# A change to a kernel

A Trainium2 kernel in raw Bass. Each change is traced through the code before it is run; then its result is given, and at the end why.

## The inputs

From the reference program:

~~~python
D_MODEL = 1024
BATCH = 1
SEQ = 256
DEPTH = 2
DEC_BATCH = 1
DEC_SEQ = 32
PAST_LEN = 256
CHUNK = 64
Q_BLOCK = 128
A_HEADS = 8
A_KV_HEADS = 2
A_HEAD_DIM = 64
IDX_HEADS = 8
IDX_DIM = 64
TOPK_MAX = 256
B_HEADS = 4
B_KEY_DIM = 128
B_VAL_DIM = 128
CONV_WIDTH = 4
D_FF = 2816
N_EXPERTS = 8
TOP_K = 2
D_FF_EXPERT = 3584
LN_EPS = 1e-5
RMS_EPS = 1e-6
DEEPNORM_ALPHA = (2 * DEPTH) ** 0.25
DEEPNORM_BETA = (8 * DEPTH) ** -0.25
A_Q = A_HEADS * A_HEAD_DIM
A_KV = A_KV_HEADS * A_HEAD_DIM
B_QK = B_HEADS * B_KEY_DIM
B_V = B_HEADS * B_VAL_DIM
B_CONV_CH = 2 * B_QK + B_V
SPLIT_WIDTHS = (A_Q, A_KV, A_KV, IDX_HEADS * IDX_DIM, IDX_DIM, IDX_HEADS,
                B_CONV_CH, B_HEADS, B_HEADS, B_V, 2 * D_MODEL)
SPLIT_POINTS = tuple(int(s) for s in np.cumsum(SPLIT_WIDTHS)[:-1])
D_IN = int(sum(SPLIT_WIDTHS))
N_DENSE = (DEPTH + 1) // 2
N_MOE = DEPTH // 2
ALIBI_SLOPES = tuple(2.0 ** (-8.0 * (h + 1) / A_HEADS) for h in range(A_HEADS))
~~~

The reference program's inputs, by name, type and shape:

~~~text
x_prompt: float32 [1, 256, 1024]
x_sample: float32 [1, 32, 1024]
cache_k: float32 [2, 1, 256, 2, 64]
cache_v: float32 [2, 1, 256, 2, 64]
cache_idx_k: float32 [2, 1, 256, 64]
state_conv: float32 [2, 1, 3, 1536]
state_gdn: float32 [2, 1, 4, 128, 128]
ln_in_g: float32 [1024]
ln_in_b: float32 [1024]
w_in: float32 [2, 1024, 5456]
conv_w: float32 [2, 4, 1536]
a_log: float32 [2, 4]
dt_bias: float32 [2, 4]
gnorm_g: float32 [2, 128]
w_oa: float32 [2, 512, 1024]
w_ob: float32 [2, 512, 1024]
w_out: float32 [2, 1024, 1024]
ln1_g: float32 [2, 1024]
ln1_b: float32 [2, 1024]
ln2_g: float32 [2, 1024]
ln2_b: float32 [2, 1024]
ffn_w1: float32 [1, 1024, 2816]
ffn_w3: float32 [1, 1024, 2816]
ffn_w2: float32 [1, 2816, 1024]
moe_router: float32 [1, 1024, 8]
moe_w1: float32 [1, 8, 1024, 3584]
moe_w3: float32 [1, 8, 1024, 3584]
moe_w2: float32 [1, 8, 3584, 1024]
~~~

## The kernel

This version passes the check below. Parts that the changes do not touch are left out, as marked.

~~~python
from contextlib import ExitStack
import concourse.bass as bass
from concourse import mybir
F32 = mybir.dt.float32
F32R = mybir.dt.float32r
I32 = mybir.dt.int32
U32 = mybir.dt.uint32
ALU = mybir.AluOpType
ACT = mybir.ActivationFunctionType
AX = mybir.AxisListType
P = 128
D = 1024
KD = D // P
SEQ, DEC, PAST = 256, 32, 256
T = SEQ + DEC
TILES = [(0, 128), (128, 128), (256, DEC)]
NT = len(TILES)
DEPTH = 2
CHUNK = 64
A_HEADS, A_KV, HD = 8, 2, 64
# ... lines 21 to 29 left out
O_KA = O_QA + A_HEADS * HD
O_VA = O_KA + A_KV * HD
O_QI = O_VA + A_KV * HD
O_KI = O_QI + IH * HD
O_WI = O_KI + HD
# ... lines 35 to 39 left out
K_CACHE = SEQ
K_SMP = SEQ + PAST
NK = SEQ + PAST + DEC
KEYS = [(0, SEQ), (0, SEQ), (K_CACHE, PAST + DEC)]
NSEL = [min(256, s // 4) for _, s in KEYS]
VT = [[0, 1], [0, 1], [2, 3, 4]]
CI = (CW - 1) + SEQ + (CW - 1) + DEC
CO = CI - (CW - 1)
C_SMP = SEQ + CW - 1
# ... lines 49 to 56 left out
def program(nc, A, OUT, upto=99):
    ctx = ExitStack()
    with ctx:
        def sb(name, shape, dt=F32):
            return ctx.enter_context(nc.sbuf_tensor(name, shape, dt))
        def sem(name):
            return ctx.enter_context(nc.semaphore(name))
        ps = [ctx.enter_context(nc.psum_tensor(f"ps{b}", [P, 512], F32)) for b in range(8)]
# ... lines 65 to 77 left out
        ident = sb("ident", [P, P])
# ... lines 79 to 85 left out
        before = sb("before", [P, P])
# ... lines 87 to 89 left out
        adm = sb("adm", [P, 2, SEQ])
# ... lines 91 to 100 left out
        cT, arena, zT, slopes, distr, identr, away, slopes4, identr4, itmp, _, oaT, obT = layout(
            ("cT", [P, CT, CO]), ("arena", [P, ARENA]), ("zT", [P, B_HEADS, T]),
            ("slopes", [P, A_HEADS, P], F32R),
# ... lines 104 to 106 left out
            ("pad", [P, OAB0 - CT * CO - B_HEADS * T - ARENA - A_HEADS * P - (2 * NT + 1) * (PAST + DEC) - 4 * P]), ("oaT", [P, 4, T]), ("obT", [P, 4, T]))
# ... lines 108 to 152 left out
        ar = Area()
        qaT = ar(4, SEQ)
        qaS = ar(4 * DEC)
        kT = ar(NK)
        kiT = ar(NK)
        qiT = ar(4, SEQ)
        qiS = ar(4 * DEC)
        wabT = ar(T)
        vtok = ar(5, A_KV * HD)
        cin = ar(CT, CI)
        vT = ar(T)
        ktok = ar(2, A_KV * HD)
        kitok = ar(2, 2 * HD)
        crow = ar(CCH)
        cw = ar(CT, 8)
        last = ar(CT, 6)
        SMAX = PAST + DEC
        RELU0 = ar.at
        relu01 = ar(2 * IH, SEQ)
        probT = arena[:, RELU0 + IH * SEQ:RELU0 + 2 * IH * SEQ]
# ... lines 173 to 183 stand in the diff
        rden = ar(NT, A_HEADS)
        wis = ar(NT, IH)
        STORED0 = ARENA - T - NT * (A_KV + 1) * HD
        assert ar.at <= STORED0, (ar.at, STORED0)
        ar.at = STORED0
        knew = ar(NT, A_KV * HD)
        inew = ar(NT, HD)
# ... lines 191 to 204 left out
        def project_units(l):
# ... lines 206 to 212 left out
            for k in (0, 4):
                v = slot(len(units), (4, 512)).rearrange("p k (c a x) -> p k c a x", a=2, x=HD)
                unit(*[(v[:, q, :, a, :], w[:, k + q, O_QA + 256 * a:O_QA + 256 * a + 256]
                        .rearrange("p (c x) -> p c x", x=HD)) for q in range(4) for a in range(2)])
# ... lines 217 to 225 left out
        def merge_units(l):
# ... lines 227 to 236 left out
            for j in range(4):
# ... lines 238 to 240 left out
                unit(*[(v[HD * a:HD * a + HD, 0:4, :], A["w_oa"][l][256 * a:256 * a + 256, c:c + 256].rearrange("(q d) n -> d q n", d=HD))
# ... lines 242 to 312 left out
        def split_high(act, n, experts=0):
# ... lines 314 to 318 left out
            nc.scalar.activation(wh[:, k % WS, :], ring[:, s:s + SLOT], ACT.Copy).then_inc(hi_ready, 1)
# ... lines 320 to 344 left out
        def pair_high(act, l, j):
            n = pair_unit(l, j)
            have(act, n)
            act.wait_ge(unit_used, n + 2 - RING)
            w, h, _ = pair_slots(l, j)
            nc.scalar.activation(h, w, ACT.Copy).then_inc(ph_ready, 1)
# ... lines 351 to 356 left out
        def pair_low(dve, l, j):
            dve.wait_ge(ph_ready, N_PAIR * l + j + 1)
            w, h, r = pair_slots(l, j)
            nc.vector.tensor_tensor(r, w, h.bitcast(F32), ALU.subtract).then_inc(pl_ready, 1)
# ... lines 361 to 364 left out
        def inputs_high(act, at, pairs):
            for j, (x, h, _) in enumerate(pairs):
                nc.scalar.activation(h, x, ACT.Copy).then_inc(x_high, 1)
# ... lines 368 to 393 left out
        with nc.Block() as block:
# ... lines 395 to 404 left out
            def _(pool):
                c = chain(pool, "pool")
                c.link(nc.gpsimd.memset(ident[:], 0.0))
                c.link(nc.gpsimd.affine_select(out=ident[:], in_=ident[:], compare_op=ALU.not_equal, fill=1.0, base=0,
# ... lines 409 to 416 left out
            def _(pe):
                pe.wait_ge(const_ready, 1)
                pe.wait_ge(ln_in, 160)
                nc.tensor.transpose(ps[0][:, 0:80], lnrow, ident[0:80, 0:80]).then_inc(ln_turned, 1)
# ... lines 421 to 428 left out
        def masks(pool):
# ... lines 430 to 445 left out
            for a in range(0, P, CHUNK):
                s = slice(a, a + CHUNK)
                c.link(nc.gpsimd.memset(cumU[s, s], 1.0))
                c.link(nc.gpsimd.memset(blk[s, s], 1.0))
            for i in range(2):
                for half in range(2):
                    k0 = (2 * i + half + 1) * CHUNK
                    if k0 < SEQ:
                        c.link(nc.gpsimd.memset(adm[half * CHUNK:half * CHUNK + CHUNK, i, k0:SEQ], NEG))
# ... lines 455 to 476 left out
            c(nc.gpsimd.tensor_copy(d16[0:CHUNK, CHUNK:P], ident[0:CHUNK, 0:CHUNK]))
            c.link(nc.gpsimd.tensor_copy(d16[CHUNK:P, CHUNK:P], ident[CHUNK:P, CHUNK:P]))
# ... lines 479 to 485 left out
        def norm(call, j, g_vec=None, b_vec=None, final=False):
            gb = gb_all
            with nc.Block() as block:
# ... lines 489 to 541 left out
                def _(pe):
                    idle_products(0 if final else 0)
                    for k in range(0 if final else KD):
                        for i, (t0, n) in enumerate(TILES):
                            if k == 0:
                                pe.wait_ge(hat_ready, i + 1)
                            ins = nc.tensor.transpose(ps[k][:, t0:t0 + P], resid[:, i, P * k:P * k + P], ident[:])
# ... lines 549 to 556 left out
        def idle_products(times):
            for _ in range(times):
                nc.tensor.matmul(ps[7][:], ident[:], ident[:].unsqueeze(1).to_broadcast([P, 4, P]), start=True, stop=True)
# ... lines 560 to 576 left out
        def moments(act, q):
# ... lines 578 to 580 left out
            nc.scalar.activation(mean, ps[S][:, 0:T], ACT.Copy, scale=1.0 / D).then_inc(nst_ready, 1)
# ... lines 582 to 625 left out
        def gates_out(act, l, q0, q1):
            for q in range(q0, q1):
# ... lines 628 to 635 left out
                if q % 2 == 0 and GATE_PAIR + q // 2 + 2 < N_PAIR:
                    pair_high(act, l, GATE_PAIR + q // 2 + 2)
# ... lines 638 to 641 left out
        it_done, it_read, pen_ready, away_ready = (sem("it_done"), sem("it_read"), sem("pen_ready"),
                                                   sem("away_ready"))
        wi_turned, wi_ready, twin_ready, wmix_ready = sem("wi_turned"), sem("wi_ready"), sem("twin_ready"), sem("wmix_ready")
        sum_done, sum_read = sem("sum_done"), sem("sum_read")
        prm_in, sm_dve, sm_act, g_ready = sem("prm_in"), sem("sm_dve"), sem("sm_act"), sem("g_ready")
        sq_ready, conv_stored = sem("sq_ready"), sem("conv_stored")
# ... lines 648 to 654 stand in the diff
        gtri = [arena[:, GTRI0 + H4 * BD * i:GTRI0 + H4 * BD * (i + 1)].rearrange("p (h t) -> p h t", h=H4) for i in range(NT)]
        sm = Area(dsm)
        prm = sm(2, H4)
        gn = sm(2)
        sp_ = sm(3, NT * H4).rearrange("p a (i h) -> p a i h", i=NT)
        lb, gv, nG, beta, eT, bE, vbf, kbGf, sq_, ssw, s2, rr = [sm(NT, H4) for _ in range(12)]
# ... lines 661 to 667 left out
        P_KI, P_QI, P_QA, P_KA, P_VA, P_CV, P_Z = 0, 1, 5, 9, 10, 11, 23
# ... lines 669 to 671 left out
        LG0 = [0, 4, 8]
        LGN = 10
# ... lines 674 to 676 left out
        def front(l):
            u0 = first["project", l]
            def turn_bank(k):
                return ps[3 + (k % 4 if k < 10 else k % 2)][:, :]
            def logit_bank(i, g):
                return ps[5 + (LG0[i] + g) % 2][:, :]
            def probT_view(ck, h0, h1):
                return probT[:, A_HEADS * P * ck + P * h0:A_HEADS * P * ck + P * h1]
            def probT2_view(ck, j):
                return probT[:, P * (2 * ck + j):P * (2 * ck + j) + P]
            def old_inputs(eng):
# ... lines 688 to 690 left out
                eng.dma_start(vtok[:, 2:4, :], A["cache_v"][l, 0].rearrange("(i p) g d -> p i (g d)", p=P)).then_inc(mix_in, 16)
                for a in range(2):
                    eng.dma_start(kitok[:, :, HD * a:HD * a + HD], A["cache_idx_k"][l, 0].rearrange("(i p) d -> p i d", p=P)
# ... lines 694 to 696 left out
            with nc.Block() as block:
                @block.sync
                def _(sp):
# ... lines 700 to 703 left out
                    for name, src, w in (("k", knew, 2 * HD), ("v", None, 2 * HD), ("idx_k", inew, HD)):
# ... lines 705 to 707 left out
                        main = vtok[:, 0:2, :] if src is None else src[:, 0:2, :]
                        tail = vtok[0:DEC, 4, :] if src is None else src[0:DEC, 2, :]
# ... lines 710 to 717 left out
                def _(pool):
# ... lines 719 to 723 left out
                    c.link(nc.gpsimd.tensor_copy(identr[:], ident[:]))
                    for h in range(A_HEADS):
                        c.link(nc.gpsimd.tensor_scalar(slopes[:, h, :], ident[:], 2.0 ** -(h + 1), None, ALU.mult))
                    for q in range(4):
                        c.link(nc.gpsimd.tensor_copy(identr4[0:DEC, DEC * q:DEC * q + DEC], ident[0:DEC, 0:DEC]))
                        for j in range(2):
                            c.link(nc.gpsimd.tensor_scalar(slopes4[0:DEC, j, DEC * q:DEC * q + DEC], ident[0:DEC, 0:DEC],
# ... lines 731 to 738 left out
                    for i, (t0, n) in enumerate(TILES):
                        nc.gpsimd.tensor_tensor(gtri[i][0:n, :, 0:n], cumU[0:n, 0:n].unsqueeze(1).to_broadcast([n, H4, n]),
                                                gv[0:n, i, :].unsqueeze(2).to_broadcast([n, H4, n]), ALU.mult)
                    keep(c, "pool")
                @block.tensor
                def _(pe):
# ... lines 745 to 784 left out
                    def conv_product(j):
                        split_product(P_CV + j, j // 2, j % 2)
# ... lines 787 to 793 left out
                    def indexer(i):
                        t0 = TILES[i][0]
                        for g in range(0, GROUPS[i], 2):
# ... lines 797 to 799 left out
                            for x in range(2):
                                for a in range(2):
                                    h = I_HEADS[2 * (g + a) + x]
                                    r = slice(HD * a, HD * a + HD)
                                    assert h % 2 == a
                                    ins = nc.tensor.matmul(turn_bank(k + a)[:, SEQ * x:SEQ * x + SEQ], qiT[r, h // 2, t0:t0 + P],
                                                           kiT[r, 0:SEQ], start=True, stop=True)
                                    if x == 1:
                                        ins.then_inc(it_done, 1)
                    def indexer_sample():
# ... lines 810 to 812 left out
                        for a in range(2):
                            r = slice(HD * a, HD * a + HD)
                            nc.tensor.matmul(turn_bank(k + a)[:, 0:SMAX], qiS[r, :], kiT[r, K_CACHE:NK], start=True, stop=True
                                             ).then_inc(it_done, 1)
                    def score_sample():
                        pe.wait_ge(wmix_ready, l + 1)
                        pe.wait_ge(it_read, l * NTURN + TURN0["I", 2] + 2)
                        for a in range(2):
                            ins = nc.tensor.matmul(ps[6][0:DEC, 0:SMAX], wmix[:, a, :], relu2[:, a, :], start=(a == 0), stop=(a == 1))
                        ins.then_inc(sum_done, 1)
                    def logits(i, g):
# ... lines 824 to 826 left out
                        q = LG0[i] + g
                        if q >= 2:
                            pe.wait_ge(exp_done, LGN * l + q)
                        for x in range(2):
                            cols = slice(SEQ * x, SEQ * x + SEQ)
                            for a in range(2):
                                h = L_HEADS[2 * (g + a) + x]
                                r = slice(HD * a, HD * a + HD)
                                assert h // 4 == a
                                nc.tensor.matmul(logit_bank(i, g + a)[:, cols], qaT[r, h % 4, t0:t0 + P], kT[r, 0:SEQ],
                                                 start=True, stop=False)
                            for a in range(2):
                                h = L_HEADS[2 * (g + a) + x]
                                b = logit_bank(i, g + a)[:, cols]
                                nc.tensor.matmul(b, slopes[:, h, :], distr[:, i, 0:SEQ], start=False, stop=False)
                                ins = nc.tensor.matmul(b, identr[:], away[:, i, 0:SEQ], start=False, stop=True)
                                if x == 1:
                                    ins.then_inc(lg_done, 1)
                    def logits_sample():
                        pe.wait_ge(away_ready, l * NT + 3)
                        pe.wait_ge(exp_done, LGN * l + LG0[2])
                        for j in range(2):
                            r = slice(HD * j, HD * j + HD)
                            nc.tensor.matmul(logit_bank(2, j)[:, 0:SMAX], qaS[r, :], kT[r, K_CACHE:NK], start=True, stop=False)
                        for j in range(2):
                            b = logit_bank(2, j)[:, 0:SMAX]
# ... lines 853 to 868 stand in the diff
                            for ck in ((0, 1), (2,))[g]:
                                kc = min(P, SMAX - P * ck)
                                for j in range(2):
                                    x = P * (2 * (ck % 2) + j)
                                    ins = nc.tensor.transpose(turn_bank(k)[0:kc, x:x + P], prob2[:, j, P * ck:P * ck + kc], ident[:])
                            ins.then_inc(it_done, 1)
                    def values(i):
# ... lines 876 to 903 stand in the diff
                    for k in range(KD):
                        if l:
                            pe.wait_ge(h_ready, KD + k + 1)
                        ins = rel.mm(ps[0][0:80, 0:T], sw[:, k, :], hT[:, k, :], start=(k == 0), stop=(k == KD - 1))
                    ins.then_inc(pj_done, 1)
# ... lines 909 to 911 left out
                    for i, (t0, n) in enumerate(TILES):
                        ins = nc.tensor.transpose(ps[5][0:n, 16 * i:16 * i + 16], wabT[HD:80, t0:t0 + n], ident[HD:80, HD:80])
                    ins.then_inc(wi_turned, 1)
                    pe.wait_ge(mix_in, 96 * (l + 1))
                    for j in range(CT):
                        ins = nc.tensor.transpose(ps[7][:, 8 * j:8 * j + 7], crow[0:7, P * j:P * j + P], ident[0:7, 0:7])
                    for i in range(2):
                        nc.tensor.transpose(ps[6][:, P * i:P * i + P], ktok[:, i, :], ident[:])
                    for i in range(2):
                        ins = nc.tensor.transpose(ps[6][:, 256 + P * i:256 + P * i + P], kitok[:, i, :], ident[:])
# ... lines 922 to 943 left out
                    conv_product(0)
# ... lines 945 to 947 left out
                    for i, (t0, n) in enumerate(TILES):
                        nc.tensor.transpose(ps[7][0:n, P * i:P * i + P], vT[:, t0:t0 + n], ident[:])
                    for i, (t0, n) in enumerate(TILES):
                        k0 = t0 if i < 2 else K_SMP
                        nc.tensor.transpose(ps[5][0:n, P * i:P * i + P], kT[:, k0:k0 + n], ident[:])
                    for i, (t0, n) in enumerate(TILES):
                        k0 = t0 if i < 2 else K_SMP
                        ins = nc.tensor.transpose(ps[6][0:n, HD * i:HD * i + HD], kiT[0:HD, k0:k0 + n], ident[0:HD, 0:HD])
                    ins.then_inc(new_turned, 1)
                    conv_product(1)
                    conv_product(2)
                    conv_product(3)
                    pe.wait_ge(new_evac, 3 * (l + 1))
                    pe.wait_ge(pen_ready, l + 1)
                    logits(0, 0)
# ... lines 963 to 986 stand in the diff
                        ins = nc.tensor.matmul(ps[6][0:8, 0:CO], sel[:, h, :], sq[:, h, :], start=(h == 0), stop=(h == 2 * H4 - 1))
                    ins.then_inc(sums_done, 1)
                    z_product(1)
                    pe.wait_ge(sums_read, l + 1)
                    for i, (t0, n) in enumerate(TILES):
                        ins = nc.tensor.transpose(ps[7][0:n, 8 * i:8 * i + 8], sst[0:8, CCOL[i]:CCOL[i] + n], ident[0:8, 0:8])
# ... lines 993 to 995 left out
                    for g in range(3):
                        for j in range(4):
                            ins = nc.tensor.transpose(ps[3 + g][0:6, P * j:P * j + P], last[:, 4 * g + j, :], ident[:])
# ... lines 999 to 1001 left out
                def _(act):
# ... lines 1003 to 1009 left out
                    def parted(dst, src, at, smp):
                        nc.scalar.activation(dst[:, at:at + SEQ], src[:, 0:SEQ], ACT.Copy)
                        return nc.scalar.activation(dst[:, smp:smp + DEC], src[:, SEQ:T], ACT.Copy)
                    def evac(m):
                        act.wait_ge(pj_done, N_CH * l + m + 1)
                        src = ps[m % 3][:, 0:T]
                        if m == P_KI:
                            parted(kiT[0:HD], src[0:HD], 0, K_SMP)
                            ins = nc.scalar.activation(wabT[HD:80, :], src[HD:80], ACT.Copy)
                        elif m < P_QA:
                            c = m - P_QI
                            nc.scalar.activation(qiT[:, c, :], src[:, 0:SEQ], ACT.Copy)
                            ins = nc.scalar.activation(qiS[:, DEC * c:DEC * c + DEC], src[:, SEQ:T], ACT.Copy)
                        elif m < P_KA:
                            c = m - P_QA
                            nc.scalar.activation(qaT[:, c, :], src[:, 0:SEQ], ACT.Copy, scale=HD ** -0.5)
                            ins = nc.scalar.activation(qaS[:, DEC * c:DEC * c + DEC], src[:, SEQ:T], ACT.Copy, scale=HD ** -0.5)
                        elif m == P_KA:
                            ins = parted(kT, src, 0, K_SMP)
                        elif m == P_VA:
                            ins = nc.scalar.activation(vT, src, ACT.Copy)
                        elif m < P_Z:
                            ins = parted(cin[:, m - P_CV, :], src, CW - 1, 2 * (CW - 1) + SEQ)
                        else:
                            ins = nc.scalar.activation(zT[:, m - P_Z, :], src, ACT.Silu)
                        ins.then_inc(pj_evac, 1)
# ... lines 1036 to 1042 left out
                    def relus(i):
                        for g in range(4):
                            k = TURN0["I", i] + g
                            act.wait_ge(it_done, l * NTURN + k + 1)
                            nc.scalar.activation(relu01[:, IH * i + 2 * g:IH * i + 2 * g + 2, :].rearrange("p h s -> p (h s)"),
                                                 turn_bank(k), ACT.Relu).then_inc(it_read, 1)
                    def relus_sample():
                        for a in range(2):
                            k = TURN0["I", 2] + a
                            act.wait_ge(it_done, l * NTURN + k + 1)
                            nc.scalar.activation(relu2[:, a, :], turn_bank(k)[:, 0:SMAX], ACT.Relu).then_inc(it_read, 1)
                    def exps(i, g0, g1):
                        for g in range(g0, g1):
                            act.wait_ge(mx_ready, LGN * l + LG0[i] + g + 1)
                            for x in range(2):
                                h = L_HEADS[2 * g + x]
                                ins = nc.scalar.activation(prob[:, h, 0:SEQ], logit_bank(i, g)[:, SEQ * x:SEQ * x + SEQ], ACT.Exp,
                                                           bias=nmx[:, i, h:h + 1], accum_out=den[:, i, h:h + 1])
                            ins.then_inc(exp_done, 1)
                    def exps_sample():
                        for j in range(2):
                            act.wait_ge(mx_ready, LGN * l + LG0[2] + j + 1)
                            nc.scalar.activation(prob2[:, j, :], logit_bank(2, j)[:, 0:SMAX], ACT.Exp, bias=nmx[:, 2, j:j + 1],
                                                 accum_out=den[:, 2, j:j + 1]).then_inc(exp_done, 1)
                    def turned(i):
# ... lines 1068 to 1074 stand in the diff
                            k = TURN0["T", 2] + g
                            act.wait_ge(it_done, l * NTURN + k + 1)
                            kc, w = (P, 4 * P) if g == 0 else (DEC, 2 * P)
                            nc.scalar.activation(probT[0:kc, 4 * P * g:4 * P * g + w], turn_bank(k)[0:kc, 0:w], ACT.Copy
# ... lines 1079 to 1085 stand in the diff
                        act.wait_ge(new_turned, l + 1)
                        nc.scalar.activation(vtok[:, 0:2, :], ps[7][:, 0:256].rearrange("p (i c) -> p i c", i=2), ACT.Copy)
                        nc.scalar.activation(vtok[0:DEC, 4, :], ps[7][0:DEC, 256:384], ACT.Copy).then_inc(new_evac, 1)
                        nc.scalar.activation(knew[:, 0:2, :], ps[5][:, 0:256].rearrange("p (i c) -> p i c", i=2), ACT.Copy)
                        nc.scalar.activation(knew[0:DEC, 2, :], ps[5][0:DEC, 256:384], ACT.Copy).then_inc(new_evac, 1)
                        nc.scalar.activation(inew[:, 0:2, :], ps[6][:, 0:128].rearrange("p (i c) -> p i c", i=2), ACT.Copy)
                        nc.scalar.activation(inew[0:DEC, 2, :], ps[6][0:DEC, 128:192], ACT.Copy).then_inc(new_evac, 1)
                    evac(P_KI)
                    evac(P_QI)
                    act.wait_ge(wi_turned, l + 1)
                    for i, (t0, n) in enumerate(TILES):
                        ins = nc.scalar.activation(wsm[0:n, i, :], ps[5][0:n, 16 * i:16 * i + 16], ACT.Copy)
                    ins.then_inc(wi_ready, 1)
                    nc.scalar.activation(hPh[:], hT[:], ACT.Copy).then_inc(hph_ready, 1)
                    evac(P_QI + 1)
# ... lines 1101 to 1109 left out
                    evac(P_QI + 2)
                    evac(P_QI + 3)
                    relus(0)
                    evac(P_QA)
                    relus(1)
                    evac(P_QA + 1)
                    relus_sample()
                    pair_high(act, l, 0)
                    evac(P_QA + 2)
                    evac(P_QA + 3)
                    evac(P_KA)
                    pair_high(act, l, 1)
                    evac(P_VA)
                    evac(P_CV)
                    news()
                    pair_high(act, l, 2)
                    evac(P_CV + 1)
                    evac(P_CV + 2)
                    pair_high(act, l, 3)
                    evac(P_CV + 3)
                    exps(0, 0, 2)
                    evac(P_CV + 4)
                    pair_high(act, l, 4)
                    exps(0, 2, 4)
                    evac(P_CV + 5)
                    turned(0)
# ... lines 1136 to 1158 stand in the diff
                    silu_square(6)
                    silu_square(7)
                    silu(8)
                    evac(P_Z)
                    pair_high(act, l, 8)
                    silu(9)
                    silu(10)
                    evac(P_Z + 1)
                    silu(11)
                    evac(P_Z + 2)
                    pair_high(act, l, 9)
                    evac(P_Z + 3)
                @block.vector
                def _(dve):
# ... lines 1173 to 1177 left out
                    for q in range(2):
                        a, b = slice(32 * q, 32 * q + 32), slice(HD + 32 * q, HD + 32 * q + 32)
                        nc.vector.tensor_copy(kiT[b, 0:SEQ], kiT[a, 0:SEQ])
# ... lines 1181 to 1185 left out
                    nc.vector.tensor_copy(cin[:, :, CW - 1 + SEQ:2 * (CW - 1) + SEQ], cwv[:, :, CW:CW + 3]).then_inc(pre_evac, 1)
# ... lines 1187 to 1189 left out
                    c.link(nc.vector.tensor_scalar(wis, wsm[:, :, 0:IH], HD ** -0.5, None, ALU.mult))
                    for q in range(4):
                        ins = nc.vector.tensor_tensor(wmix[DEC * q:DEC * q + DEC, :, :],
                                                      ident[0:DEC, 0:DEC].unsqueeze(1).to_broadcast([DEC, 2, DEC]),
                                                      wis[0:DEC, 2, 2 * q:2 * q + 2].unsqueeze(2).to_broadcast([DEC, 2, DEC]), ALU.mult)
# ... lines 1195 to 1253 left out
                    def maxima(i, g0, g1):
                        for g in range(g0, g1):
                            dve.wait_ge(lg_done, LGN * l + LG0[i] + g + 1)
                            h = L_HEADS[2 * g]
                            nc.vector.tensor_reduce(nmx[:, i, h:h + 2], logit_bank(i, g).rearrange("p (h s) -> p h s", h=2),
                                                    AX.X, ALU.max, negate=True).then_inc(mx_ready, 1)
                    def maxima_sample():
                        for j in range(2):
# ... lines 1262 to 1281 stand in the diff
                            tap = cw[:, j, a:a + 1]
                            src = cin[:, j, a:a + CO]
                            if a == 0:
                                c.link(nc.vector.tensor_scalar(cT[:, j, :], src, tap, None, ALU.mult))
                            else:
                                ins = nc.vector.scalar_tensor_tensor(out=cT[:, j, :], in0=src, scalar=tap, in1=cT[:, j, :],
# ... lines 1288 to 1292 left out
                        nc.vector.tensor_copy(last[:, j, 0:3], cin[:, j, SEQ:SEQ + 3])
                        return nc.vector.tensor_copy(last[:, j, 3:6], cin[:, j, CI - 3:CI])
                    choose(0)
                    pair_low(dve, l, 0)
                    dve.wait_ge(sum_done, l + 1)
                    nc.vector.tensor_copy(score2[0:DEC, :], ps[6][0:DEC, 0:SMAX]).then_inc(sum_read, 1)
                    choose(1)
                    pair_low(dve, l, 1)
                    choose(2)
                    pair_low(dve, l, 2)
# ... lines 1303 to 1326 stand in the diff
                        ins = conv(j)
                    ins.then_inc(last_ready, 1)
                    dve.wait_ge(sums_done, l + 1)
                    nc.vector.tensor_copy(sst[0:8, :], ps[6][0:8, 0:CO]).then_inc(sums_read, 1)
                    dve.wait_ge(sums_turned, l + 1)
# ... lines 1332 to 1335 left out
                    pair_low(dve, l, 8)
# ... lines 1337 to 1340 left out
        PREP = ["grow", "KK", "ktok", "MdT", "QKT", "MoT", "P2", "vtok", "P2T", "X1", "P4", "P4T", "X2", "P8", "X3", "X3T",
                "B", "BT", "Y1", "B2", "TT", "u", "wT"]
        BY_DVE = {"grow", "KK", "ktok", "QKT", "vtok", "X1", "X2", "X3", "Y1", "TT"}
# ... lines 1344 to 1382 left out
        FILL = {"grow": 8, "KK": 6, "ktok": 8, "MdT": 8, "QKT": 4, "MoT": 4, "P2": 2, "vtok": 2, "P2T": 2, "X1": 3, "P4": 2, "P4T": 2,
# ... lines 1384 to 1389 left out
        def delta(l):
# ... lines 1391 to 1407 left out
            def chunks(n):
                return [slice(a, a + min(n, CHUNK)) for a in range(0, n, CHUNK)]
            def v4(ap, n, w):
                return ap[0:n, 0:H4 * w].rearrange("p (h x) -> p h x", h=H4)
            def step_of(q):
                i, r0, s, ch = SEQS[q]
                n = min(CHUNK, TILES[i][1])
                other = slice(n, 2 * n) if r0 == 0 else slice(0, n)
                return i, n, slice(r0, r0 + n), other, slice(2 * r0, 2 * r0 + 2 * n), s, ch
# ... lines 1417 to 1421 left out
            with nc.Block() as block:
# ... lines 1423 to 1431 left out
                def _(pool):
# ... lines 1433 to 1436 left out
                    for i, (t0, n) in enumerate(TILES):
                        d = tl[i]
                        pool.wait_ge(n_ready, sb_ + i + 1)
                        G.tensor_tensor(d["Mo"][0:n], d["E"][0:n], off16[0:n, 0:min(n, CHUNK)].unsqueeze(1).to_broadcast([n, H4, min(n, CHUNK)]), ALU.mult
# ... lines 1441 to 1447 left out
                def _(pe):
# ... lines 1449 to 1456 left out
                    def turns(src):
                        def f(i, n, h, b):
                            for R in chunks(n):
                                ins = nc.tensor.matmul(v4(b, n, min(n, CHUNK))[R, h, :], tl[i][src][R, h, :], ident[R, R], start=True, stop=True)
# ... lines 1461 to 1470 left out
                    def deep(lhs, rhs):
                        def f(i, n, h, b):
                            for R in chunks(n):
                                c = slice(CCOL[i] + R.start, CCOL[i] + R.stop)
# ... lines 1475 to 1478 left out
                    def tok(c0):
                        def f(i, n, h, b):
                            return nc.tensor.transpose(v4(b, n, BD)[:, h, :], cT[:, c0 + h, CCOL[i]:CCOL[i] + n], ident[:])
# ... lines 1482 to 1490 left out
                    ROUND = {
# ... lines 1492 to 1498 left out
                        "vtok": (tok(2 * H4), []),
# ... lines 1500 to 1512 left out
                        "u": (mul("TT", "vb", BD), ["TT", "vtok"]),
# ... lines 1514 to 1608 left out
                    for k, i in enumerate((1, 2, 0)):
                        n = TILES[i][1]
                        rows_ = slice(0, n) if i < 2 else slice(n, 2 * n)
                        pe.wait_ge(on_ready, sb_ + k + 1)
                        for h in range(H4):
                            ins = nc.tensor.transpose(turned_out(i)[:, h, :], tl[i]["on"][rows_, h, :], ident[rows_, rows_])
                        ins.then_inc(ot_done, 1)
                @block.scalar
                def _(act):
# ... lines 1618 to 1642 left out
                    def copies(r, dst):
                        for i, (t0, n) in enumerate(TILES):
                            act.wait_ge(prep_done, at_round(r, i))
                            if r == "wT":
                                nq = min(n, CHUNK)
                                for a in range(n // nq):
                                    x = 3 * nq if a else 0
                                    ins = nc.scalar.activation(tl[i]["wq"][:, :, x:x + nq], w_bank(i, a), ACT.Copy, scale=-1.0)
                                ins.then_inc(prep_act, 1)
                            else:
                                nc.scalar.activation(tl[i][dst][0:n], v4(bank(r, i), n, BD if r == "u" else min(n, CHUNK)), ACT.Copy
# ... lines 1654 to 1658 left out
                    def o1(q):
                        i, n, R, Q, cols, s, ch = step_of(q)
                        act.wait_ge(ws_done, (NQ - 1) * l + (1, 0, 2, 3, 4)[q])
                        nc.scalar.activation(tl[i]["o"][Q], v4(a_bank(q), P, BD)[Q], ACT.Copy).then_inc(o1_ready, 1)
                    def squares(i, k):
                        n = TILES[i][1]
                        rows_ = slice(0, n) if i < 2 else slice(n, 2 * n)
# ... lines 1666 to 1693 left out
                def _(dve):
# ... lines 1695 to 1698 left out
                    def allh(m, R, c0=0):
                        q = min(R.stop - R.start, CHUNK)
                        return m[R, c0:c0 + q].unsqueeze(1).to_broadcast([R.stop - R.start, H4, q])
                    def scaled(dst, src, n, f):
                        return V.tensor_tensor(dst[0:n], v4(src, n, BD), f.unsqueeze(2).to_broadcast([n, H4, BD]), ALU.mult)
# ... lines 1704 to 1715 left out
                    pair_low(dve, l, 9)
# ... lines 1717 to 1725 left out
                    for i, (t0, n) in enumerate(TILES):
# ... lines 1727 to 1732 left out
                        V.tensor_tensor(d["Md"][0:n], d["E"][0:n], allh(d16, slice(0, n)), ALU.mult).then_inc(prep_dve, 1)
# ... lines 1734 to 1751 left out
                    for i, (t0, n) in enumerate(TILES):
                        d = tl[i]
                        dve.wait_ge(prep_act, evac_of("MoT", i)[1])
                        V.tensor_tensor(d["X"][0:n], d["MdT"][0:n], allh(d16, slice(0, n), CHUNK), ALU.add).then_inc(x_ready, 1)
                    pair_low_half(dve, l, 11, 0)
                    for i, (t0, n) in enumerate(TILES):
                        dve.wait_ge(prep_done, at_round("vtok", i))
                        scaled(tl[i]["vb"], bank("vtok", i), n, vbf[0:n, i, :]).then_inc(prep_dve, 1)
# ... lines 1760 to 1796 left out
                    def joined(i, k, q):
                        n = TILES[i][1]
                        rows_ = slice(0, n) if i < 2 else slice(n, 2 * n)
# ... lines 1800 to 1832 left out
                    for i in (1, 2, 0):
                        n = TILES[i][1]
                        rows_ = slice(0, n) if i < 2 else slice(n, 2 * n)
                        f = rr[rows_, i, :].unsqueeze(2).to_broadcast([n, H4, BD])
# ... lines 1837 to 1841 left out
        def merge(l):
# ... lines 1843 to 1845 left out
            with nc.Block() as block:
# ... lines 1847 to 1896 left out
                def _(act):
                    act.wait_ge(ob_ready, NT * (l + 1))
                    inputs_high(act, at + 1, merge_inputs[1:])
                    for j in range(N_MERGE):
# ... lines 1901 to 1906 left out
                        for c in range(2 if j < KD // 2 else 0):
# ... lines 1908 to 1910 left out
                            nc.scalar.activation(mTh[:, 2 * j + c, :], mo_[:, c, 0:T], ACT.Copy).then_inc(m_hi, 1)
# ... lines 1912 to 1956 left out
        def dense_mlp():
            n0 = first["mlp", 0]
            with nc.Block() as block:
# ... lines 1960 to 2027 left out
                def _(act):
# ... lines 2029 to 2031 left out
                    for u in range(N_FFN):
# ... lines 2033 to 2037 left out
                        for c in range(2):
# ... lines 2039 to 2044 left out
                            else:
                                act.wait_ge(g_full, m + 1)
                                nc.scalar.activation(gTh[:, m, :], gfull[:, c, :], ACT.Copy).then_inc(g_high, 1)
# ... lines 2048 to 2115 left out
        def moe():
            iu = flag
            with nc.Block() as block:
# ... lines 2119 to 2163 left out
                def turn_slots(pe, i):
                    pe.wait_ge(ohg_ready, i + 1)
                    pe.wait_ge(e_ready, EGRP * i + EGRP - 1)
                    for t in range(NT):
                        rel.mm(ps[7][0:CAP, P * t:P * t + P], ohg[:, t, :], ident[:], is_transpose=True, start=True, stop=True)
# ... lines 2169 to 2199 left out
                def expert_scalar(act, i, u, on):
# ... lines 2201 to 2210 left out
                    if q == 3 and 1 <= g <= EGRP:
                        act.wait_ge(e_turned, EGRP * i + g)
                        nc.scalar.activation(gEh[:, 4 * g - 4:4 * g, :], turned_view(g - 1), ACT.Copy).then_inc(e_high, 1)
# ... lines 2214 to 2221 left out
                def gathered(act, i, h, low):
# ... lines 2223 to 2226 left out
                    else:
                        act.wait_ge(ga_done, 4 * i + 2 * h + 2)
                        nc.scalar.activation(xgl[:, 4 * h:4 * h + 4, :], v, ACT.Copy).then_inc(xg_ready, 1)
# ... lines 2230 to 2366 left out
                def _(act):
# ... lines 2368 to 2370 left out
                    for c in range(2):
                        w = slice(512 * c, 512 * c + 512)
                        for i, (t0, n) in enumerate(TILES):
                            act.wait_ge(tk_turned, NT * c + i + 1)
                            nc.scalar.activation(htokh[0:n, i, w], ps[2 * i + c][0:n, :], ACT.Copy)
                            nc.scalar.activation(resid[0:n, i, w], ps[2 * i + c][0:n, :], ACT.Copy, scale=ALPHA).then_inc(tk_high, 1)
# ... lines 2377 to 2379 left out
                    for h in range(2):
# ... lines 2381 to 2383 left out
                        nc.scalar.activation(xgl[:, 4 * h:4 * h + 4, :], ps[2 + h][:, 0:4 * CAP].rearrange("p (k t) -> p k t", k=4),
                                             ACT.Copy).then_inc(xg_ready, 1)
# ... lines 2386 to 2520 left out
~~~

## The check

Each version is built for the chip and then run in the instruction-level simulator with its race detector on. The run must end, and the outputs must be finite and agree with the reference within bounds. A version can fail by a data race, a semaphore race, a deadlock, NaN or inf, wrong values, a read of memory that it has not written, or a refusal by the build. The simulator fills memory that was never written with NaN and refuses most reads of bytes that still belong to an earlier tile.

## Change 1, to the kernel above

~~~diff
--- before.py
+++ after.py
@@ -173,11 +173,10 @@
         PROB0 = ar.at
         prob = ar(A_HEADS, SEQ)
         relu2 = arena[:, PROB0:PROB0 + 2 * SMAX].rearrange("p (a s) -> p a s", a=2)
-        prob2 = relu2
+        prob2 = ar(2, SMAX)
         score2 = ar(SMAX)
         wmix = ar(2, DEC)
         score = ar(SMAX)
-        orow = ar(A_HEADS * HD)
         top8 = ar(8)
         nmx = ar(NT, A_HEADS)
         den = ar(NT, A_HEADS)
@@ -648,7 +647,7 @@
         decay_done, decay_read, sums_done, sums_read, sums_turned = (sem("decay_done"), sem("decay_read"), sem("sums_done"),
                                                                      sem("sums_read"), sem("sums_turned"))
         lg_done, mx_ready, exp_done = sem("lg_done"), sem("mx_ready"), sem("exp_done")
-        v_done, orow_ready, o_turned, oa_ready = sem("v_done"), sem("orow_ready"), sem("o_turned"), sem("oa_ready")
+        v_done, share_ready, oa_ready = sem("v_done"), sem("share_ready"), sem("oa_ready")
         H4 = B_HEADS
         GTRI0 = RELU0
         sq = arena[:, 0:2 * H4 * CO].rearrange("p (h t) -> p h t", h=2 * H4)
@@ -853,16 +852,17 @@
                             nc.tensor.matmul(b, slopes4[0:DEC, j, :], distr[0:DEC, 2, :], start=False, stop=False)
                             nc.tensor.matmul(b, identr4[0:DEC, :], away[0:DEC, 2, :], start=False, stop=True).then_inc(lg_done, 1)
                     def turn(i):
-                        pe.wait_ge(exp_done, LGN * l + LG0[i] + 4)
                         for g in range(4):
                             k = TURN0["T", i] + g
-                            ck, h0 = g // 2, 4 * (g % 2)
+                            ck, h0 = g % 2, 4 * (g // 2)
+                            if ck == 0:
+                                pe.wait_ge(share_ready, 5 * l + 2 * i + g // 2 + 1)
                             it_room(k)
                             for q in range(4):
                                 ins = nc.tensor.transpose(turn_bank(k)[:, P * q:P * q + P], prob[:, h0 + q, P * ck:P * ck + P], ident[:])
                             ins.then_inc(it_done, 1)
                     def turn_sample():
-                        pe.wait_ge(exp_done, LGN * (l + 1))
+                        pe.wait_ge(share_ready, 5 * (l + 1))
                         for g in range(2):
                             k = TURN0["T", 2] + g
                             it_room(k)
@@ -876,28 +876,20 @@
                         pe.wait_ge(it_read, l * NTURN + TURN0["T", i] + 4)
                         if i:
                             pe.wait_ge(oa_ready, l * NT + i)
-                        for h in range(A_HEADS):
-                            for ck in range(2):
-                                ins = nc.tensor.matmul(ps[7][:, HD * h:HD * h + HD], probT_view(ck, h, h + 1),
-                                                       vtok[:, ck, HD * (h // 4):HD * (h // 4) + HD], start=(ck == 0), stop=(ck == 1))
+                        for ck in range(2):
+                            for j in range(2):
+                                r = slice(HD * j, HD * j + HD)
+                                ins = nc.tensor.matmul(ps[7][r, :], vtok[:, ck, r], probT_view(ck, 4 * j, 4 * j + 4), start=(ck == 0), stop=(ck == 1))
                         ins.then_inc(v_done, 1)
                     def values_sample():
                         pe.wait_ge(it_read, l * NTURN + TURN0["T", 2] + 2)
                         pe.wait_ge(oa_ready, l * NT + 2)
-                        for j in range(2):
-                            for ck in range(3):
-                                kc = min(P, SMAX - P * ck)
-                                ins = nc.tensor.matmul(ps[7][:, HD * j:HD * j + HD], probT2_view(ck, j)[0:kc],
-                                                       vtok[0:kc, 2 + ck, HD * j:HD * j + HD], start=(ck == 0), stop=(ck == 2))
+                        for ck in range(3):
+                            kc = min(P, SMAX - P * ck)
+                            for j in range(2):
+                                r = slice(HD * j, HD * j + HD)
+                                ins = nc.tensor.matmul(ps[7][r, 0:P], vtok[0:kc, 2 + ck, r], probT2_view(ck, j)[0:kc], start=(ck == 0), stop=(ck == 2))
                         ins.then_inc(v_done, 1)
-                    def turn_out(i):
-                        pe.wait_ge(orow_ready, l * NT + i + 1)
-                        for q in range(4):
-                            ins = nc.tensor.transpose(ps[7][:, P * q:P * q + P], orow[:, P * q:P * q + P], ident[:])
-                        ins.then_inc(o_turned, 1)
-                    def turn_out_sample():
-                        pe.wait_ge(orow_ready, l * NT + 3)
-                        nc.tensor.transpose(ps[7][:, 0:P], orow[:, 0:P], ident[:]).then_inc(o_turned, 1)
                     idle_products(5 if l else 0)
                     sw = slot(u0, (8, 80))
                     have(pe, u0)
@@ -963,24 +955,21 @@
                     conv_product(4)
                     logits(0, 2)
                     conv_product(5)
-                    turn(0)
                     logits(1, 0)
                     conv_product(6)
+                    turn(0)
+                    conv_product(7)
                     values(0)
                     logits(1, 2)
-                    conv_product(7)
-                    turn_out(0)
+                    conv_product(8)
+                    logits_sample()
+                    conv_product(9)
                     turn(1)
-                    logits_sample()
-                    conv_product(8)
+                    conv_product(10)
                     values(1)
-                    conv_product(9)
                     turn_sample()
-                    turn_out(1)
-                    conv_product(10)
+                    conv_product(11)
                     values_sample()
-                    conv_product(11)
-                    turn_out_sample()
                     z_product(0)
                     for h in range(2 * H4):
                         pe.wait_ge(sq_ready, 2 * H4 * l + h + 1)
@@ -1068,7 +1057,7 @@
                         for g in range(4):
                             k = TURN0["T", i] + g
                             act.wait_ge(it_done, l * NTURN + k + 1)
-                            nc.scalar.activation(probT_view(g // 2, 4 * (g % 2), 4 * (g % 2) + 4), turn_bank(k), ACT.Copy
+                            nc.scalar.activation(probT_view(g % 2, 4 * (g // 2), 4 * (g // 2) + 4), turn_bank(k), ACT.Copy
                                                  ).then_inc(it_read, 1)
                     def turned_sample():
                         for g in range(2):
@@ -1079,7 +1068,7 @@
                                                  ).then_inc(it_read, 1)
                     def outs(i):
                         t0, n = TILES[i]
-                        act.wait_ge(o_turned, l * NT + i + 1)
+                        act.wait_ge(v_done, l * NT + i + 1)
                         nc.scalar.activation(oaT[:, :, t0:t0 + n], ps[7][:, 0:4 * n].rearrange("p (c t) -> p c t", c=4), ACT.Copy
                                              ).then_inc(oa_ready, 1)
                     def news():
@@ -1136,23 +1125,23 @@
                     exps(1, 0, 2)
                     evac(P_CV + 6)
                     pair_high(act, l, 5)
-                    exps(1, 2, 4)
                     evac(P_CV + 7)
                     outs(0)
-                    turned(1)
+                    exps(1, 2, 4)
+                    evac(P_CV + 8)
+                    pair_high(act, l, 6)
                     exps_sample()
                     silu_square(0)
-                    evac(P_CV + 8)
                     silu_square(1)
+                    evac(P_CV + 9)
+                    turned(1)
                     silu_square(2)
-                    pair_high(act, l, 6)
-                    evac(P_CV + 9)
+                    evac(P_CV + 10)
+                    pair_high(act, l, 7)
+                    outs(1)
                     turned_sample()
-                    outs(1)
                     silu_square(3)
                     silu_square(4)
-                    evac(P_CV + 10)
-                    pair_high(act, l, 7)
                     evac(P_CV + 11)
                     outs(2)
                     silu_square(5)
@@ -1262,20 +1251,18 @@
                             dve.wait_ge(lg_done, LGN * l + LG0[2] + j + 1)
                             nc.vector.tensor_reduce(nmx[:, 2, j:j + 1], logit_bank(2, j)[:, 0:SMAX], AX.X, ALU.max, negate=True
                                                     ).then_inc(mx_ready, 1)
-                    def normalise(i):
-                        dve.wait_ge(v_done, l * NT + i + 1)
+                    def shares(i):
+                        dve.wait_ge(exp_done, LGN * l + LG0[i] + 4)
                         c.link(nc.vector.reciprocal(rden[:, i, :], den[:, i, :]))
-                        nc.vector.tensor_tensor(orow.rearrange("p (q j d) -> p j q d", q=4, j=2),
-                                                ps[7][:, :].rearrange("p (j q d) -> p j q d", j=2, q=4),
-                                                rden[:, i, :].rearrange("p (j q) -> p j q", j=2).unsqueeze(3)
-                                                .to_broadcast([P, 2, 4, HD]), ALU.mult).then_inc(orow_ready, 1)
-                    def normalise_sample():
-                        dve.wait_ge(v_done, l * NT + 3)
+                        for h in (0, 4):
+                            x = prob[:, h:h + 4, :]
+                            nc.vector.tensor_tensor(x, x, rden[:, i, h:h + 4].unsqueeze(2).to_broadcast([P, 4, SEQ]), ALU.mult
+                                                    ).then_inc(share_ready, 1)
+                    def shares_sample():
+                        dve.wait_ge(exp_done, LGN * (l + 1))
                         c.link(nc.vector.reciprocal(rden[:, 2, 0:2], den[:, 2, 0:2]))
-                        nc.vector.tensor_tensor(orow[:, 0:P].rearrange("p (j d) -> p j d", j=2),
-                                                ps[7][:, 0:P].rearrange("p (j d) -> p j d", j=2),
-                                                rden[:, 2, 0:2].unsqueeze(2).to_broadcast([P, 2, HD]), ALU.mult
-                                                ).then_inc(orow_ready, 1)
+                        nc.vector.tensor_tensor(prob2, prob2, rden[:, 2, 0:2].unsqueeze(2).to_broadcast([P, 2, SMAX]), ALU.mult
+                                                ).then_inc(share_ready, 1)
                     def conv(j):
                         dve.wait_ge(pj_evac, N_CH * l + P_CV + j + 1)
                         for a in range(CW):
@@ -1303,24 +1290,24 @@
                     maxima(0, 0, 2)
                     conv(0)
                     maxima(0, 2, 4)
+                    pair_low(dve, l, 3)
+                    shares(0)
+                    maxima(1, 0, 2)
                     conv(1)
-                    pair_low(dve, l, 3)
-                    maxima(1, 0, 2)
                     conv(2)
+                    pair_low(dve, l, 4)
+                    maxima(1, 2, 4)
                     conv(3)
-                    normalise(0)
-                    maxima(1, 2, 4)
-                    pair_low(dve, l, 4)
+                    shares(1)
+                    maxima_sample()
                     conv(4)
-                    maxima_sample()
+                    pair_low(dve, l, 5)
+                    shares_sample()
                     conv(5)
-                    pair_low(dve, l, 5)
                     conv(6)
-                    normalise(1)
                     conv(7)
                     pair_low(dve, l, 6)
                     conv(8)
-                    normalise_sample()
                     conv(9)
                     pair_low(dve, l, 7)
                     for j in range(10, CT):
~~~

### Trace

1. Hunks in order.
 - Arena: `prob2` becomes its own `ar(2, SMAX)` (576 columns) and `orow` (512) goes.
 - Semaphores: `orow_ready` and `o_turned` are replaced by `share_ready`.
 - PE `turn`: chunk and head order change, with waits on `share_ready`.
 - PE `values`, `values_sample`: operands swapped, output in ps[7] halves. `turn_out*` go.
 - PE issue order changes.
 - ACT: `turned` indices, `outs` wait, issue order.
 - DVE: `normalise*` become `shares*`, scaling `prob` and `prob2` in place; issue order changes.

2. Space. The arena grows by 576 - 512 = 64 columns, 256 bytes per partition. ARENA is left out, so the slack of `assert ar.at <= STORED0` cannot be formed. `RELU0`, `PROB0` and `GTRI0` precede the change and stay; `knew` starts at the fixed `STORED0`.

3. Indices. `turn` visits g=0: ck 0, h0 0; g=1: ck 1, h0 0; g=2: ck 0, h0 4; g=3: ck 1, h0 4. `turned` writes `probT_view(g % 2, 4 * (g // 2), ...)`, the same four blocks. `share_ready` values at l=0: `turn(0)` waits for 1 and 2, `turn(1)` for 3 and 4, `turn_sample` for 5. DVE increments 2+2+1 in that order. At l=1 the first wait is 6. The counts agree.

4. Does the swapped product give the old layout? Old `orow` ordered columns (q j d), so the transpose put head 4j+q at partition 64j+d, block q. New: `ps[7][r, :]` with stationary `vtok[:, ck, r]` (128x64) and moving `probT_view(ck, 4 * j, 4 * j + 4)` (128x512) puts head 4j+q at partition 64j+d, columns 128q+t. It is equal, and `outs` reads it as (c t). For the sample, the moving block is 128 wide with column 32q+t; `outs(2)` splits 0:128 into four blocks of 32. The last chunk has kc=32 and reads `vtok[0:32, 4]`, which `news` wrote.

5. Legality and accumulation. The output is one 2 KiB bank, 512 fp32, at start partition 0 or 64. Groups j=0 and j=1 are open together in ps[7]. Does j=1's start clear j=0's bits? The Trainium skill's PSUM page limits the zero region to the quadrants written: j=0 covers quadrants 0-1, j=1 quadrants 2-3. Each group has start at ck=0 and stop at its last ck, so none is cleared midway. All row tiles start at row 0.

6. `shares(0)`: waits `exp_done` 4, after all eight heads of `den[:, 0, :]` and `prob`. The reciprocal is linked, as the Vector page's stale-scalar warning requires; the two multiplies touch disjoint heads and fully match in and out. `shares_sample` waits for 10, when `prob2` has all 128x576 values from `exps_sample`. No byte is unwritten.

7. Who overwrites `prob`? `exps(1, 0, 2)` follows `turned(0)` on ACT, which waited for all four `it_done` of `turn(0)`; those follow `share_ready` 2. Closed. `relu2` still lies on `prob`: `exps(0)` follows maxima, which follow DVE's wait on `sum_done`, so its reader has finished.

8. `probT`. `turned(1)` follows `outs(0)`, which waits `v_done` 1, so `values(0)` has read it. `turned_sample` now follows `outs(1)`, which waits `v_done` 2. `turned(0)` overwrites the second half of `relu01`, whose reader `choose(1)` precedes maxima on DVE. All ordered.

9. ps[7]. `values(1)` waits `oa_ready` 1 and `values_sample` waits 2, so evacuations precede rewrites. After `outs(2)`, the next printed ps[7] write is the sums transpose, behind `sq_ready` 8; ACT issues `silu_square(7)` after `outs(2)`, and its queue is strict FIFO. `values(0)` follows the `new_evac` wait for 3.

10. `sq` overlays arena columns 0:2328 (8x291), including `qaT`, `qaS`, `kT`, `kiT` and the head of `qiT`. Can `silu_square(0)` beat a logits read? It follows `exps_sample`, which waits `mx_ready` 10, hence `lg_done` 10 and every logits product. Closed. Bank 6 for the sums also follows `exps_sample` through `sq_ready`.

11. Logit banks 5 and 6. `logits(1, 0)` waits `exp_done` 4, `logits(1, 2)` 6, `logits_sample` 8. ACT emits these in the same order. Each `exp_done` follows its maxima through `mx_ready`, so both readers are done.

12. Deadlock, first stretch. PE: logits(1,0), conv 6, turn(0), conv 7, values(0), logits(1,2). Conv 6 uses pair 3, whose `pair_low(dve, l, 3)` precedes `shares(0)` and needs `pair_high` 3, before CV+3. The turns need `turned(0)`, placed after evac(CV+5), and conv 5 was already issued. `exps(1, 0, 2)` needs `maxima(1, 0, 2)`, right after `shares(0)`. Then `outs(0)` needs only values(0).

13. Middle. PE conv 8 uses pair 4; DVE reaches `pair_low` 4 after conv(1) and conv(2), which need CV+1 and CV+2. `exps(1, 2, 4)` needs `maxima(1, 2, 4)`, next on DVE. ACT evac(CV+8) then finds conv 8 issued. `exps_sample` needs `maxima_sample`, after `shares(1)` (`exp_done` 8, met). logits_sample and conv 9 precede turn(1), so evac(CV+9) is not behind `turned(1)`. `turn(1)` may stall on bank room until `turned(1)`, which waits on the groups of `turn(1)` already issued, earlier ACT work, conv(0), conv(1) and CV+9.

14. End. Conv 10 needs pair 5: DVE passes conv(4) and `pair_low` 5 before `shares_sample`. evac(CV+10) follows. `pair_high` 7 may wait for old units; RING is left out, but PE can pass values(1) (it_read and `oa_ready` 1 met), turn_sample (`share_ready` 5 met from `exps_sample`) and conv 11 without later ACT work if room lags two turns, as two alternating banks imply. Likewise pair 4's last use, conv 9, is reachable before `pair_high` 6, and conv 7 before `pair_high` 5. Next `outs(1)`, `turned_sample`, evac(CV+11), `outs(2)`: each producer is earlier on PE.

15. Projection banks ps[m % 3] keep their order conv 6 to 11 on PE and ACT; each evacuation three back precedes the need. The body of `it_room` is left out, but turn numbering 10 to 19 keeps its order.

16. Forecast: no fault is found. The riskiest new access is the interleaved pair of groups in ps[7], closed by `r = slice(HD * j, HD * j + HD)`, which keeps them in disjoint quadrants. Next is the earlier `exps_sample`, closed by the separate `prob2 = ar(2, SMAX)`. Residual doubt lies in the hidden arena slack and the unprinted ring waits.

Verdict before the run: it passes the check (chance of passing: 84 in 100).

### Result

The version passed the check. It also gave the right result on a Trainium2 chip.

## Why change 1 passed

A near version failed with a data race:

~~~text
RaceCondition: Single-core race (core 0)
WRITE(arena) without proper synchronization with prior op READ(arena) which is PE instruction #485, but this WRITE is only synchronized with PE instructions through #458.
Prior Instruction I-932 :  PE Matmult wait:S[it_read]>=13 out=[dt.float32@ps3_set:[[512, 128], [1, 128]]] in=[dt.float32@ident_set:[[128, 128], [1, 128]], dt.float32@arena_set+14448:[[20000, 128], [1, 128]]] start_tensor_calc=True stop_tensor_calc=True is_transpose=True tile_size=(128, 128) tile_position=(0, 0) 
[cut]
~~~

From that version to this one:

~~~diff
--- before.py
+++ after.py
@@ -174,5 +174,5 @@
         prob = ar(A_HEADS, SEQ)
         relu2 = arena[:, PROB0:PROB0 + 2 * SMAX].rearrange("p (a s) -> p a s", a=2)
-        prob2 = relu2
+        prob2 = ar(2, SMAX)
         score2 = ar(SMAX)
         wmix = ar(2, DEC)
~~~

The change moves `exps_sample()` ahead of `turned(1)` on ACT, and `logits_sample()` ahead of `turn(1)` on PE. `exps_sample` waits on `mx_ready`, hence on `lg_done` from `logits_sample`. None of these waits covers the transposes of `turn(1)`, issued later, which read `prob`. In the old order ACT first passed `turned(1)`, whose `it_done` waits covered those reads, so `prob2 = relu2` was safe.

`relu2` covers 2 x 288 = 576 columns from `PROB0`: heads 0 and 1 of `prob` and 64 columns of head 2. `prob2 = ar(2, SMAX)` gives the sample its own columns, so neither the exponentials of `exps_sample` nor the in-place product in `shares_sample` touches `prob`.

The near version differs only in that line. Its message names a PE transpose from `arena` into `ps3` with `it_read` at 13 as the reader, and an arena write ordered with PE only through #458 rather than #485. The reader is likely the first group of `turn(1)`. The writer is cut; it is likely the Exp write of `exps_sample`. The rule comes from the message: a write must be ordered after an earlier read of the same bytes.

The two groups in `ps[7]` hold by a skill page's rule: on trn2 a start clears bits only in the quadrants it writes, and `r` keeps the groups apart.

The trace in hindsight. Step 16 decides the main risk by naming the earlier `exps_sample` and `prob2 = ar(2, SMAX)`, but ranks it second and never traces the pair. Step 7 asks who overwrites `prob` and follows `exps(1, 0, 2)` and, for the reader of `relu2`, `exps(0)`; it does not test `exps_sample` against the reads of `turn(1)`. Steps 3 to 5 soundly close the share counts, the layout and the `ps[7]` groups.

Step 2 left the arena slack open, and the built version settles that the 64 extra columns fit. Steps 14 and 15 rested on the left-out `RING` and `it_room`, and step 8 on the left-out reader of `relu01`. The simulator run settles that no hang or race was found there; the chip run shows only that the result was right.

To carry over. When a producer is moved earlier on its queue and its buffer was an alias of another, check which waits used to cover the other buffer's last readers, and whether the new order still passes them or the buffer now has bytes of its own.
